# A change to a kernel

A Trainium2 kernel in raw Bass. Each change is traced through the code before it is run; then its result is given, and at the end why.

## The inputs

From the reference program:

~~~python
D_MODEL = 1024
BATCH = 1
SEQ = 256
DEPTH = 1
CHUNK = 64
N_ATTN_HEADS = 8
HEAD_DIM = 64
ATTN_WIDTH = N_ATTN_HEADS * HEAD_DIM
CONV_GROUPS = 8
CONV_WIDTH_CH = 512
CONV_K = 3
Q_BLOCK = 128
FFN_HIDDEN = int(math.ceil(8 * D_MODEL / 3 / 256) * 256)
RMS_EPS = 1e-6
_COLS = [ATTN_WIDTH, ATTN_WIDTH, ATTN_WIDTH, N_ATTN_HEADS,
         CONV_WIDTH_CH, CONV_WIDTH_CH, CONV_WIDTH_CH,
         D_MODEL, D_MODEL]
IN_COLS = sum(_COLS)
_SPLITS = list(np.cumsum(_COLS)[:-1])
MEM_LEN = 256
RET_HEADS = 4
RET_HEAD_DIM = 128
RET_WIDTH = RET_HEADS * RET_HEAD_DIM
DIFF_HEADS = 4
DIFF_HALF_DIM = 64
DIFF_V_DIM = 2 * DIFF_HALF_DIM
DIFF_WIDTH = DIFF_HEADS * DIFF_V_DIM
MIX_WIDTH = RET_WIDTH + DIFF_WIDTH
IN_COLS_2 = 4 * RET_WIDTH + 3 * DIFF_WIDTH
MEM_HEADS = 4
MEM_HEAD_DIM = D_MODEL // MEM_HEADS
D_FF = 2816
CHUNK_2 = 128
EPS = 1e-6
NEG_BIG = -1e30
_drawn_inputs = setup_inputs
def setup_inputs(seed=0):
    out = dict(first_inputs(seed))
    for name, value in second_inputs(seed + 1).items():
        if name != "x":
            out[name + "_2"] = value
    return out
def setup_inputs(seed=0):
    import zlib
    import numpy as np
    out = dict(_drawn_inputs(seed))
    spreads = {}
    factors = {'norm_ffn1_2': 8.0,
     'norm_mix_2': 4.164,
     'ret_norm_2': 8.0,
     'diff_q_norm_2': 8.0,
     'diff_k_norm_2': 8.0,
     'diff_norm_2': 64.0,
     'norm_mem_q_2': 8.0,
     'norm_mem_kv_2': 8.0,
     'mem_q_norm_2': 8.0,
     'mem_k_norm_2': 8.0,
     'norm_ffn2_2': 26.08,
     'norm_out_2': 8.384}
    for name, (base, spread) in spreads.items():
        noise = np.random.default_rng([zlib.crc32(name.encode()), seed]).standard_normal(out[name].shape)
        drawn = base * np.exp(spread * noise) if base else spread * noise
        out[name] = __import__('jax').numpy.asarray(drawn.astype(out[name].dtype))
    for name, factor in factors.items():
        out[name] = (out[name] * factor).astype(out[name].dtype)
    return out
~~~

## The kernel

This version passes the check below. Parts that the changes do not touch are left out, as marked.

~~~python
from contextlib import ExitStack
import concourse.bass as bass
from concourse import mybir
F32 = mybir.dt.float32
F32R = mybir.dt.float32r
ALU = mybir.AluOpType
ACT = mybir.ActivationFunctionType
AX = mybir.AxisListType.X
P = 128
T = 256
D = 1024
KD = D // P
# ... lines 13 to 17 left out
LAM_INIT = 0.2
# ... lines 19 to 22 left out
DQ, DK, DV, RQ, RK, RV, RG = 102, 104, 106, 108, 110, 112, 114
# ... lines 24 to 36 left out
def through_banks(chunks, first=0):
# ... lines 38 to 51 left out
S_FFN0, S_FFN1, S_MIX2, S_MEMQ, S_FFN2, S_OUT = range(6)
LAST = [OUT1 + 4, FFN[0] + FFN_CHUNKS, FFN[1] + FFN_CHUNKS, OUT2 + 4, OUTM + 4, FFN[2] + FFN_CHUNKS]
# ... lines 54 to 66 stand in the diff
            return ctx.enter_context(nc.sbuf_tensor(name, shape, dt))
        def sem(name):
            return ctx.enter_context(nc.semaphore(name))
        def shared(*parts):
            with ExitStack() as turn:
                return [turn.enter_context(nc.sbuf_tensor(name, shape, dt)) for name, shape, dt in parts]
# ... lines 73 to 75 left out
        q_hi, mem_k_lo = sb("q_hi", [P, KD, T], F32R), sb("mem_k_lo", [P, KD, T], F32R)
# ... lines 77 to 83 left out
        act_both = sb("act_both", [P, KD, 2, T], F32R)
        act_hi, act_lo = act_both[:, :, 0, :], act_both[:, :, 1, :]
        mix_hi = sb("mix_hi", [P, KD, T], F32R)
        mix_lo = sb("mix_lo", [P, KD, T], F32R)
        ffn_hi = sb("ffn_hi", [P, 2, T], F32R)
        ffn_lo = sb("ffn_lo", [P, 2, T], F32R)
        last_hi = sb("last_hi", [P, 2, T], F32R)
        last_lo = sb("last_lo", [P, 2, T], F32R)
        rs = sb("rs", [P, T])
        diag = sb("diag", [P, 2, P])
        norms = sb("norms", [P, 100])
        sq_out = sb("sq_out", [P, 512])
        h_sq = sb("h_sq", [P, 2, T])
# ... lines 97 to 111 stand in the diff
        idle = L0[:, 0, :]
        gain_rows = k_T[:, :, :].rearrange("p a b -> p (a b)")
        m_n = gate[:, 8:16, :].rearrange("p a b -> p (a b)").rearrange("p (t d) -> p t d", t=2)
        mem_nat = L1[:, :, :].rearrange("p a b -> p (a b)").rearrange("p (t d) -> p t d", t=2)
# ... lines 116 to 123 stand in the diff
        mem_blocks = v_flat.rearrange("p (k n) -> p k n", k=KD)
        k_flat = k_mem[:, :, :].rearrange("p a b -> p (a b)")
# ... lines 126 to 130 left out
        sel = table[:, 0:4, :].rearrange("p a b -> p (a b)").rearrange("p (h m) -> p h m", h=8)
        sel_r = mix_hi[:, 4:8, :].rearrange("p a b -> p (a b)").rearrange("p (h m) -> p h m", h=8)
# ... lines 133 to 140 stand in the diff
        raw_dq_both = gate[:, 8:12, :].rearrange("p a b -> p (a b)").rearrange("p (k n) -> p k n", k=8)
        k_n = [gate[:, 2 * t:2 * t + 2, :].rearrange("p a b -> p (a b)") for t in range(2)]
        rq_T, rk_T = gate[:, 8:12, :], gate[:, 12:16, :]
        rv_tok = [forget[:, 2 * t:2 * t + 2, :].rearrange("p a b -> p (a b)") for t in range(2)]
# ... lines 145 to 149 left out
        unused = [gate[:, 8:12, :], gate[:, 12:16, :]]
# ... lines 151 to 161 stand in the diff
        last_sums = norms[:, 0:3]
# ... lines 163 to 172 left out
        lam, lam_e, lam_p = small[:, 1:2], small[:, 2:4], small[:, 4:6]
        up_banks, gate_banks = (ctx.enter_context(nc.psum_tensor(n, [P, 2, 512], F32)) for n in ("up_banks", "gate_banks"))
        bank = [x[:, i, :] for x in (up_banks, gate_banks) for i in range(2)]
        bank += [ctx.enter_context(nc.psum_tensor(f"bank{i}", [P, 512], F32))[:, :] for i in range(4, 8)]
        pair = [b.rearrange("p (a t) -> p a t", a=2) for b in bank]
        quad = [b.rearrange("p (a t) -> p a t", a=4) for b in bank]
        UP, SUM, AUX, ACC = 0, 2, 3, 4
        gate_halves, up_halves = (x[:, :, :].rearrange("p m (s t) -> p m t s", s=2) for x in (gate_banks, up_banks))
        SCORES, TURN, VALUES = (ACC, ACC + 1, UP, UP + 1), (ACC + 2, SUM, SUM, UP), (ACC + 3, AUX, AUX, UP + 1)
        TURN_Q = (SUM, AUX, ACC, ACC + 1)
        MEM_TURN = (SUM, AUX, UP, UP + 1)
        DIFF_OUT, RET_OUT = (ACC + 3, SUM), (SUM, AUX)
# ... lines 185 to 188 left out
        const_landed, par_landed = sem("const_landed"), sem("par_landed")
# ... lines 190 to 205 left out
        zeroed, par_turned, par_ready = sem("zeroed"), sem("par_turned"), sem("par_ready")
        x_turned, x_done = sem("x_turned"), sem("x_done")
        act_hi_done, act_lo_done = sem("act_hi_done"), sem("act_lo_done")
        aux_done, aux_free = sem("aux_done"), sem("aux_free")
# ... lines 210 to 215 left out
        rsum_done, rmean_done, rsq_done, rd_done = sem("rsum_done"), sem("rmean_done"), sem("rsq_done"), sem("rd_done")
# ... lines 217 to 223 stand in the diff
        mixhi_done, mixlo_done = sem("mixhi_done"), sem("mixlo_done")
# ... lines 225 to 232 left out
        lam_done, lamx_done = sem("lam_done"), sem("lamx_done")
# ... lines 234 to 239 left out
        dve_step, pool_step = sem("dve_step"), sem("pool_step")
# ... lines 241 to 265 left out
        def parameter_rows(engine, r, n, src, cols=P, at=0):
            engine.dma_start(par_rows[r:r + n, at:at + cols], src).then_inc(par_landed, 16)
        def parameters(engine):
            engine.wait_ge(zeroed, 3)
# ... lines 270 to 297 left out
        def _(sp):
            def slot(c):
                return c % RING
            def free(c):
                if isinstance(c, int) and c < RING:
                    return
                sp.wait_ge(lo_done, c - RING + 1)
# ... lines 305 to 317 left out
            def norm_rows(name):
                sp.dma_start(gain_rows[:, :], a[name][0:1, :].to_broadcast([P, D])).then_inc(rows_landed, 16)
# ... lines 320 to 341 left out
            def x_part(i):
                cols = slice(256 * i, 256 * i + 256)
                sp.dma_start(x_n[:, :, cols], a["x"][0].rearrange("(t p) d -> p t d", p=P)[:, :, cols]).then_inc(x_landed[i], 16)
            def first_weights(i, at, width, done):
                cols = slice(at, at + width)
                sp.dma_start(first_rows_of(stage, i)[:, :, cols],
# ... lines 348 to 354 left out
            x_part(2)
# ... lines 356 to 362 stand in the diff
            rows(V, w_in, 0, 4, 1024, 512, slot(V))
            parameters(sp)
            rows(V + 1, w_in, 512, 4, 1024, 512, slot(V + 1))
            more_parameters(sp)
            for r in range(0, P, 32):
                sp.dma_start(sel[r:r + 32, :, :], a["consts"][0:32, C_END:C_END + 1024].rearrange("p (h m) -> p h m", h=8)
# ... lines 369 to 378 left out
            for i in range(4):
                rows(BR0 + i, a["w_branch"][0, i % 2], 0, 4, 512 * (i // 2), 512, slot(BR0 + i))
                if i == 1:
                    sp.wait_ge(y_done, 4)
                    sp.wait_ge(z_done, 2)
# ... lines 384 to 386 left out
            sp.wait_ge(pv_done, 4)
# ... lines 388 to 394 left out
            sp.wait_ge(m_gained, 4)
            norm_rows("norm_ffn_post")
            def key_blocks(j):
                if j == 0:
                    sp.wait_ge(kscaled_done, 4)
# ... lines 400 to 409 left out
            def diff_query_blocks():
                wait_read(sp, DQ + 1)
# ... lines 412 to 443 left out
        def _(pe):
            def three(dst, w, lo_w, x, lo_x, first, last, group=True):
                pe.matmul(dst, w, x, start=first, stop=False, skip_group_check=not group)
                pe.matmul(dst, w, lo_x, start=False, stop=False, skip_group_check=not group)
                return pe.matmul(dst, lo_w, x, start=False, stop=last, skip_group_check=not group)
# ... lines 449 to 470 left out
            def first_part():
# ... lines 472 to 481 left out
                for k in range(2):
                    for m in range(2):
                        pe.matmul(dst[:, m, :], wl[:, k, m * P:m * P + P], act_hi[:, k, :], start=False, stop=False,
                                  skip_group_check=True)
            def first_queries(i, j, ready, low_ready):
# ... lines 487 to 489 left out
                for k in range(2):
                    pe.wait_ge(act_lo_done, 2 * i + k + 1)
                    for m in range(2):
                        w = wh[:, k, 256 * j + m * P:256 * j + m * P + P]
                        pe.matmul(dst[:, m, :], w, act_hi[:, 2 * i + k, :], start=i == 0 and k == 0 and m == 0, stop=False,
                                  skip_group_check=True)
# ... lines 496 to 537 left out
            def up_blocks(c):
# ... lines 539 to 541 left out
                for m in range(2):
# ... lines 543 to 551 left out
                    for k in range(KD):
                        mm = pe.matmul(bank[UP + m][:, T:2 * T], wl[:, k, ms], act_hi[:, k, :], start=False, stop=k == KD - 1,
                                       skip_group_check=True)
# ... lines 555 to 586 left out
            def factor_rows(i, to):
                pe.wait_ge(diag_done, i + 1)
                for t in range(2):
                    mm = pe.matmul(bank[to][:, t * P:t * P + P], ones, diag[:, t, :], start=True, stop=True)
                mm.then_inc(rows_done, 1)
            def turn_x(n, h):
                for p in (2 * h, 2 * h + 1):
                    for t in range(2):
                        pe.wait_ge(x_done, 4 * n + 2 * h + max(t, p % 2) + 1)
                        for m in range(2):
                            d0 = (2 * p + m) * P
                            mm = pe.transpose(pair[ACC + p][:, m, t * P:t * P + P], x_n[:, t, d0:d0 + P], ident)
                    mm.then_inc(x_turned, 1)
# ... lines 600 to 606 stand in the diff
                    pe.wait_ge(lg_free, first + g - 2)
# ... lines 608 to 621 stand in the diff
                wh = w_hi[:, c % RING, :].rearrange("p (k n) -> p k n", k=2)
                wl = w_lo[:, c % RING, :].rearrange("p (k n) -> p k n", k=2)
                down_product(wh, wl, hid_hi, hid_lo, first, done, cleared, cleared_before, between)
            def down_product(wh, wl, hid_hi, hid_lo, first, done=None, cleared=None, cleared_before=0, between=None, order=range(4)):
                for q in order:
# ... lines 627 to 630 left out
                    ts, ns = slice(q % 2 * P, q % 2 * P + P), slice(512 * (q // 2), 512 * (q // 2) + 512)
# ... lines 632 to 742 left out
            for i in (2, 3):
                hi_ready, lo_ready = ((half_hi_done, 3), (half_lo_done, 3)) if i == 2 else ((hi_done, 4), (lo_done, 4))
# ... lines 745 to 751 stand in the diff
            up_tok(V, act_hi, act_lo, 0)
            pe.wait_ge(par_landed, 16 * 24)
# ... lines 754 to 790 stand in the diff
            def turn_probs(e, tile, src, maps, e0):
# ... lines 792 to 794 left out
                for i in range(4):
                    mm = pe.transpose(quad[ACC + (e - e0) % 4][:, i, :], src(maps + i), ident)
                mm.then_inc(tp_done, 1)
# ... lines 798 to 803 stand in the diff
                turn_probs(e, 1, lambda m: L1[:, m, k0:k0 + P], 4 * (e % 2), 0)
# ... lines 805 to 807 left out
            for b in range(4):
                own = [slice(64 * i, 64 * i + 64) for i in range(2)]
                vs = [slice(b * P + 64 * i, b * P + 64 * i + 64) for i in range(2)]
                for i in range(2):
                    pe.matmul(pair[ACC + b][own[i], 0, :], v_tok[:, 0, vs[i]], p_T0[:, 2 * b + i, :],
# ... lines 813 to 878 left out
            def turn_diff_keys(t):
                pe.wait_ge(kn_done, t + 1)
                aux(A_DK[t])
                for h in range(4):
                    mm = pe.transpose(quad[AUX][:, h, :], k_n[t][:, h * P:h * P + P], ident)
                mm.then_inc(aux_done, 1)
# ... lines 885 to 887 left out
            turn_diff_keys(1)
# ... lines 889 to 899 stand in the diff
            turn_probs(6, 2, lambda m: L0[:, 2 * m, :], 0, 6)
# ... lines 901 to 906 left out
            for t in range(2):
                for h in range(4):
                    hs = slice(h * P, h * P + P)
# ... lines 910 to 921 left out
            for t in range(2):
# ... lines 923 to 925 left out
                else:
                    pe.wait_ge(aux_free, A_DK[1] + 1)
# ... lines 928 to 1036 left out
        def _(act):
            copy, table_exp = ACT.Copy, ACT.Exp
# ... lines 1039 to 1049 left out
            def gained(gains, col, turned, after, blocks=range(KD)):
                for b in blocks:
# ... lines 1052 to 1054 left out
                    act.activation(act_hi[:, b, :], pair[ACC + b // 2][:, b % 2, :], copy,
                                   scale=gains[:, col + b:col + b + 1]).then_inc(act_hi_done, 1)
# ... lines 1057 to 1090 left out
            def feed_forward(f):
# ... lines 1092 to 1095 left out
                def hidden_hi(t, i, after, to):
# ... lines 1097 to 1099 left out
                    act.activation(to, h_T, copy).then_inc(ffn_hi_done, 1)
# ... lines 1101 to 1118 left out
            act.wait_ge(zeroed, 2)
# ... lines 1120 to 1126 left out
            def first_hi(i, at, width, ready, done):
                act.wait_ge(ready, 16)
                cols = slice(at, at + width)
                act.activation(first_rows_of(w_hi, i)[:, :, cols], first_rows_of(stage, i)[:, :, cols], copy).then_inc(done, 1)
# ... lines 1131 to 1145 left out
            first_gained(3)
            deviation(N_X0)
# ... lines 1148 to 1158 stand in the diff
            act.wait_ge(fz_done, 1)
            act.activation(fe, fe, table_exp).then_inc(fexp_done, 1)
            scaled_tok(V, 1, v_tok[:, 1, :], factors[N_X0])
# ... lines 1162 to 1176 stand in the diff
            exps(0, L0, P)
# ... lines 1178 to 1183 left out
            def conv_hi(b):
                act.wait_ge(y_done, b + 1)
                if b == 0:
                    act.wait_ge(aux_done, A_F + 1)
                act.activation(mix_hi[:, b, :], y_T[:, b % 2, :], copy).then_inc(mixhi_done, 1)
            def keep_probs(e, to):
                act.wait_ge(tp_done, e + 1)
                act.activation(to, quad[ACC + (e if e < 6 else e - 6) % 4], copy).then_inc(tp_free, 1)
            hi(16)
# ... lines 1193 to 1198 stand in the diff
            for e in range(2, 4):
# ... lines 1200 to 1208 left out
            act.wait_ge(lg_done, 8)
# ... lines 1210 to 1215 left out
            for b in range(4):
                act.wait_ge(pv_done, b + 1)
                act.activation(mix_hi[:, 4 + b, :], pair[ACC + b][:, 0, :], copy).then_inc(mixhi_done, 1)
# ... lines 1219 to 1233 left out
            def merged_hi(b):
                act.wait_ge(merged_turned, b // 2 + 1)
                act.activation(act_hi[:, b, :], pair[UP + b // 2 % 2][:, b % 2, :], copy).then_inc(act_hi_done, 1)
# ... lines 1237 to 1245 left out
            def key_read(p, t):
                src = token_result(act, MEMK + 2 * p, t)
# ... lines 1248 to 1253 left out
                act.activation(raw_k[:, t, 512 * p:512 * p + 512], src, copy).then_inc(up_free_act, 1)
            for b in range(KD):
# ... lines 1256 to 1261 left out
                act.activation(mix_hi[:, b, :], k_mem[:, b, :], copy,
                               scale=par[:, G_MEMKV + b:G_MEMKV + b + 1]).then_inc(mem_hi_done, 1)
# ... lines 1264 to 1316 left out
            def diff_query_in(t):
                src = token_result(act, DQ, t)
                act.activation(q_sq[t][:, :, :].rearrange("p a b -> p (a b)"), src, ACT.Square).then_inc(dqsq_done, 1)
                act.activation(raw_dq[t], src, copy).then_inc(up_free_act, 1)
            def diff_key_in(t):
                src = token_result(act, DK, t)
# ... lines 1323 to 1363 left out
            def head_sums(bank_, t, to, place, done, function, shift=None):
                for h in range(4):
                    i = slice(4 * t + h, 4 * t + h + 1)
                    bias = 0.0 if shift is None else shift[:, i]
# ... lines 1368 to 1424 left out
            def query_in(p, t):
                src = token_result(act, MEMQ + 2 * p, t)
# ... lines 1427 to 1440 left out
            def mem_exps(h):
                act.wait_ge(max_done, 4 + h + 1)
                for t in range(2):
                    i = 2 * h + t
                    e = act.activation(p_mem[:, i, :], pair[SCORES[h]][:, t, :], table_exp, bias=nmax[:, i:i + 1],
                                       scale=q_f[:, i:i + 1], accum_out=psum_[:, i:i + 1])
# ... lines 1447 to 1530 left out
        def _(dve):
            steps = [0]
            def then(ins):
                steps[0] += 1
                ins.then_inc(dve_step, 1)
                dve.wait_ge(dve_step, steps[0])
# ... lines 1537 to 1561 left out
            def spread(n):
# ... lines 1563 to 1565 left out
                for t in range(2):
                    ins = dve.tensor_scalar(diag[:, t, :], ident, factors[n][:, t:t + 1], None, ALU.mult)
                ins.then_inc(diag_done, 1)
            def residual(s, q, scale=None):
                src, x = quarter(dve, s, q), of_x(x_n, q)
                if scale is None:
                    dve.tensor_tensor(x, src, x, ALU.add).then_inc(x_done, 1)
                else:
                    dve.scalar_tensor_tensor(x, src, scale, x, ALU.mult, ALU.add).then_inc(x_done, 1)
            def after_norm(n, s, rows):
# ... lines 1576 to 1583 left out
                for q in range(4):
                    x, t = of_x(x_n, q), q % 2
                    dve.scalar_tensor_tensor(x, of_x(m_n, q), factors[n][:, t:t + 1], x, ALU.mult, ALU.add).then_inc(x_done, 1)
# ... lines 1587 to 1603 left out
            def softmax_max(tile, L, nk):
                o = 8 * (tile % 2)
                dve.wait_ge(dve_step, steps[0])
                dve.tensor_reduce(nmax[:, o:o + 8], L[:, :, 0:nk], AX, ALU.max, negate=True).then_inc(max_done, 1)
            def inverse_sums(tile):
                o = 8 * (tile % 2)
                dve.wait_ge(exp_done, tile + 1)
                then(dve.reciprocal(prec[:, o:o + 8], psum_[:, o:o + 8]))
                return o
            def read_scores(g, first):
                qt, b = g // 4, g % 4
                nk = P * (qt + 1)
                L = L1 if qt else L0
                dve.wait_ge(lg_done, first + g + 1)
# ... lines 1618 to 1623 stand in the diff
                    else:
                        ins = dve.scalar_tensor_tensor(L[:, m, :], src, diff_f[:, 8 * qt + m:8 * qt + m + 1],
                                                       alibi[:, b, T - nk:T], ALU.mult, ALU.add)
                ins.then_inc(lg_free, 1)
                dve.wait_ge(lg_free, first + g + 1)
            def gate_sum(done):
                dve.wait_ge(used, done)
                dve.tensor_reduce(g_s, gate_halves, AX, ALU.add).then_inc(gate_read, 1)
            def feed_forward(f, extra=None, then_low=None):
                base = FFN[f]
                def gate_part(t, i):
# ... lines 1635 to 1640 left out
                    dve.tensor_tensor(g_s, g_s, over(rs), ALU.mult).then_inc(gate_scaled, 1)
                def silu_part(t, i):
                    dve.wait_ge(silu_done, t + (f * PAIRS + i + 1))
                    dve.tensor_tensor(silu, silu, over(rs), ALU.mult).then_inc(silu_scaled, 1)
                def up_part(t, i, chunk, to=ffn_lo[:, :, :], of=ffn_hi[:, :, :]):
                    n = f * PAIRS + i + 1
                    dve.wait_ge(used, t * 3 + (chunk + 1))
                    dve.tensor_reduce(u_s, up_halves, AX, ALU.add).then_inc(up_read, 1)
# ... lines 1649 to 1652 left out
                    dve.tensor_tensor(to, h_T, of.bitcast(F32), ALU.subtract).then_inc(ffn_lo_done, 1)
# ... lines 1654 to 1678 left out
            dve.tensor_copy(first_gain[:, :], bank[ACC + 2][:, 0:KD]).then_inc(gain_done, 1)
            def first_lo(i, at, width, ready, done):
                dve.wait_ge(*ready)
                cols = slice(at, at + width)
                dve.tensor_tensor(first_rows_of(w_lo, i)[:, :, cols], first_rows_of(stage, i)[:, :, cols],
                                  first_rows_of(w_hi, i)[:, :, cols].bitcast(F32), ALU.subtract).then_inc(done, 1)
            def first_gained(part):
                for m in range(2):
                    b = 2 * part + m
                    dve.wait_ge(act_hi_done, b + 1)
                    dve.scalar_tensor_tensor(act_lo[:, b, :], pair[ACC + m][:, 0, :], first_gain[:, b:b + 1],
                                             act_hi[:, b, :].bitcast(F32), ALU.mult, ALU.subtract).then_inc(act_lo_done, 1)
# ... lines 1691 to 1709 left out
            lo(3)
# ... lines 1711 to 1717 stand in the diff
                dve.wait_ge(first_done, c - Q + 1)
                dve.scalar_tensor_tensor(q_T[:, b:b + 2, :], pair[FIRST_BANKS[c]], 0.125, over(rs), ALU.mult, ALU.mult
                                         ).then_inc(up_free, 1)
            def key_block(b):
# ... lines 1722 to 1725 left out
                dve.tensor_reduce(k_T[:, b, :], bank[FIRST_BANKS[(K + b // 2, b % 2)]].rearrange("p (s t) -> p t s", s=2),
                                  AX, ALU.add).then_inc(up_free, 1)
# ... lines 1728 to 1735 left out
            dve.tensor_tensor(k_T[:, :, :], k_T[:, :, :], over(rs, 4), ALU.mult)
            dve.wait_ge(par_turned, 1)
            dve.tensor_copy(par[:, :], bank[SUM][:, 0:P]).then_inc(par_ready, 1)
            dve.wait_ge(par_ready, 1)
            dve.tensor_tensor(lam_p[0:64, 0:1], par[0:64, LAMQ:LAMQ + 1], par[0:64, LAMK:LAMK + 1], ALU.mult)
            dve.tensor_tensor(lam_p[64:P, 1:2], par[64:P, LAMQ:LAMQ + 1], par[64:P, LAMK:LAMK + 1], ALU.mult
# ... lines 1742 to 1772 stand in the diff
                read_scores(g, 0)
            softmax_max(0, L0, P)
            scaled(HC + 1, hc_T[:, 1, :, :], rs, 13)
# ... lines 1776 to 1780 left out
            def normal(tile, L, nk):
# ... lines 1782 to 1796 left out
            def conv_lo(b):
                dve.wait_ge(mixhi_done, b + 1)
                dve.tensor_tensor(mix_lo[:, b, :], y_T[:, b % 2, :], mix_hi[:, b, :].bitcast(F32), ALU.subtract
# ... lines 1800 to 1803 left out
            normal(1, L1, T)
# ... lines 1805 to 1810 stand in the diff
            conv_lo(2)
# ... lines 1812 to 1815 left out
            for b in range(4):
                dve.wait_ge(mixhi_done, 4 + b + 1)
                dve.tensor_tensor(mix_lo[:, 4 + b, :], pair[ACC + b][:, 0, :], mix_hi[:, 4 + b, :].bitcast(F32),
                                  ALU.subtract).then_inc(mixlo_done, 1)
            lo(21)
            lo(22)
            def merge(j):
                cols = slice(512 * (j // 2), 512 * (j // 2) + 512)
                dve.wait_ge(gates_done, 2 * j + 2)
                for t in range(2):
# ... lines 1826 to 1830 left out
                    dve.tensor_tensor(y, bank[ACC + 2 * (j % 2) + t], y, ALU.mult).then_inc(br_free, 1)
                    if j % 2:
                        dve.wait_ge(br_free, 2 * j + t + 1)
                        dve.tensor_tensor(c, c, y, ALU.add).then_inc(merged, 1)
            def merged_lo(h):
                for b in range(4 * h, 4 * h + 4):
                    dve.wait_ge(act_hi_done, 8 + b // 2 * 2 + 2)
                    dve.tensor_tensor(act_lo[:, b, :], pair[UP + b // 2 % 2][:, b % 2, :], act_hi[:, b, :].bitcast(F32),
                                      ALU.subtract).then_inc(act_lo_done, 1)
# ... lines 1840 to 1853 left out
            for b in range(KD):
# ... lines 1855 to 1857 left out
                dve.scalar_tensor_tensor(mix_lo[:, b, :], k_mem[:, b, :], par[:, G_MEMKV + b:G_MEMKV + b + 1],
                                         mix_hi[:, b, :].bitcast(F32), ALU.mult, ALU.subtract).then_inc(mem_lo_done, 1)
# ... lines 1860 to 1923 left out
            for t in range(2):
                dve.wait_ge(dqsq_done, t + 1)
                ins = dve.tensor_reduce(diff_f[:, 8 * t:8 * t + 8], groups(q_sq[t][:, :, :].rearrange("p a b -> p (a b)")), AX, ALU.add)
# ... lines 1927 to 1954 left out
            def difference(tile, L, nk):
# ... lines 1956 to 1960 left out
                for h in range(4):
                    ins = dve.scalar_tensor_tensor(L[:, 2 * h, 0:nk], L[:, 2 * h + 1, 0:nk], prec[:, o + 2 * h + 1:o + 2 * h + 2],
# ... lines 1963 to 2004 left out
            for t in range(2):
# ... lines 2006 to 2008 left out
                for h in range(4):
                    i = 4 * t + h
                    ins = dve.tensor_scalar(ret_n[:, t, h * P:h * P + P], quad[RET_OUT[t]][:, h, :], ro_mean[:, i:i + 1],
# ... lines 2012 to 2043 left out
            def queries(h):
                dve.wait_ge(q_hi_done, h + 1)
                for i in range(2):
                    ins = dve.scalar_tensor_tensor(q_lo[h][:, i, :], pair[TURN_Q[h]][:, i, :], par[:, MQN + i:MQN + i + 1],
# ... lines 2048 to 2123 left out
            def last_part(part):
                if part:
                    dve.wait_ge(used, LAST[S_OUT])
                    dve.wait_ge(x_done, 4 * S_OUT + 4)
                    x, src = x_n[:, 1, 768:D], gate_banks[:, 0, 0:256]
                else:
                    dve.wait_ge(acc_done, 3 * S_OUT + 4)
                    x, src = x_n[:, 1, 512:D], bank[ACC + 3]
                dve.scalar_tensor_tensor(x, src, 0.5, x, ALU.mult, ALU.add).then_inc(x_done, 1)
# ... lines 2133 to 2141 left out
            def last_bias():
                dve.wait_ge(ssq_done, 4 * N_OUT + 4)
                then(dve.tensor_tensor(last_sums[:, 2:3], square_sums[N_OUT][:, 2:3], last_sums[:, 0:1], ALU.add))
                dve.tensor_scalar(last_sums[:, 2:3], last_sums[:, 2:3], 1.0 / D, EPS, ALU.mult, ALU.add).then_inc(last_bias_done, 1)
# ... lines 2146 to 2171 left out
        def _(pool):
            steps = [0]
            def then(ins):
                steps[0] += 1
                ins.then_inc(pool_step, 1)
                pool.wait_ge(pool_step, steps[0])
            then(pool.memset(ident, 1.0))
            pool.affine_select(ident, ident, [[-1, P]], ALU.is_equal, 0.0, base=0, channel_multiplier=1).then_inc(ident_ready, 1)
# ... lines 2180 to 2188 stand in the diff
                pool.tensor_tensor(zs, zs, hc_T[:, j, :, :], ALU.mult).then_inc(z_done, 1)
            pool.wait_ge(kf_done, 1)
            for h in range(4):
                wait_read(pool, MEMK + h - h % 2 + 1)
                for t in range(2):
                    k = raw_k[:, t, 256 * h:256 * h + 256]
                    ins = pool.tensor_scalar(k, k, k_f[:, 2 * h + t:2 * h + t + 1], None, ALU.mult)
                ins.then_inc(kscaled_done, 1)
# ... lines 2197 to 2201 left out
def constants():
# ... lines 2203 to 2205 left out
    tri = np.concatenate([i[:, None] <= i[None, :], np.ones((P, P))], 1)
    causal = np.where(P + q >= k, 0.0, -1e30)
    sel = (i[:, None, None] == np.arange(8)[None, :, None]) * np.ones((1, 1, P))
# ... lines 2209 to 2230 left out
~~~

## The check

Each version is built for the chip and then run in the instruction-level simulator with its race detector on. The run must end, and the outputs must be finite and agree with the reference within bounds. A version can fail by a data race, a semaphore race, a deadlock, NaN or inf, wrong values, a read of memory that it has not written, or a refusal by the build. The simulator fills memory that was never written with NaN and refuses most reads of bytes that still belong to an earlier tile. The race detector takes semaphore waits and drains, with what follows from them, as order. Queue order serves between TensorE's matmuls and transposes, except in the row-tile case below; on another engine it does not order a compute instruction's write after an earlier compute instruction's read, whatever the distance. It also counts as data races, when nothing orders them, two engines on one PSUM bank and 32-partition quadrant, reads included; two matmuls from different row tiles of one tiling mode into one bank and quadrant; and two Pool instructions in which different Q7 cores both read or both write the same 16 partitions, the cores being counted from each operand's start partition. A wait on an engine's compute instruction covers its earlier compute instructions. Most reads of SBUF or PSUM bytes last written under another tensor's name are refused, padding included.

## Change 1, to the kernel above

~~~diff
--- before.py
+++ after.py
@@ -54,13 +54,13 @@
 BY_TOKENS = [0, 2, 1, 3]
 N_X0, N_MEM, N_POST0, N_FFN0, N_POST1, N_FFN1, N_MIX2, N_MEMQ, N_FFN2, N_OUT = range(10)
 ROWS = [N_X0, N_FFN0, N_FFN1, N_MIX2, N_FFN2]
-A_F, A_LOGF, A_CUM = 0, 1, 2
-A_DK = [3, 4]
-A_BEFORE_FFN = [3, 3, 5]
+A_F = 0
+A_DK = [1, 2]
+A_BEFORE_FFN = [1, 1, 3]
 G_MIX_PRE, G_MIX_POST, G_FFN_PRE, G_FFN_POST = 0, 8, 16, 24
 G_FFN1, G_MIX2, G_MEMQ, G_MEMKV, G_FFN2 = 32, 40, 48, 56, 64
 CONV, RETN, DIFN, MQN, MKN, DQN, DKN, LAMQ, LAMK, BF = 80, 92, 93, 94, 96, 98, 99, 100, 101, 102
-C_ID, C_ONE, C_HALVES, C_TRI, C_CAUSAL, C_END = 0, 128, 256, 384, 640, 896
+C_CAUSAL, C_END = 640, 896
 def build(nc, a, out):
     with ExitStack() as ctx:
         def sb(name, shape, dt=F32):
@@ -97,15 +97,14 @@
         h_std = sb("h_std", [P, 2, T])
         k_T = sb("k_T", [P, 4, T])
         L1 = sb("L1", [P, 8, T])
-        const = sb("const", [P, C_END])
+        ident_, ones_, causal_ = sb("ident", [P, P]), sb("ones", [P, P]), sb("causal", [P, T])
         par_rows = sb("par_rows", [P, P])
         par = sb("par", [P, P])
         first_rows = sb("first_rows", [KD, P])
         first_gain = sb("first_gain", [P, KD])
         wf = sb("wf", [P, KD, 8])
         forget = sb("forget", [P, 4, T])
-        fz, fe, logf = (forget[:, i, :] for i in range(3))
-        logf_tok = sb("logf_tok", [P, 2, P])
+        fz, fe, cum, f_low = (forget[0:64, i, :] for i in range(4))
         c_tok = sb("c_tok", [P, 2, 8])
         small = sb("small", [P, 160])
         eps_t = sb("eps_t", [P, 1])
@@ -116,8 +115,7 @@
         mem_T = q_pad[:, :, :, :].rearrange("p a b t -> p (a b) t")
         p_T0 = mem_T
         p_T1 = k_T[:, :, :].rearrange("p a b -> p (a b)").rearrange("p (m q) -> p m q", m=8)
-        wf_hi = mix_hi[:, 0:4, :].rearrange("p a b -> p (a b)").rearrange("p (k n) -> p k n", k=KD)
-        wf_lo = mix_lo[:, 0:4, :].rearrange("p a b -> p (a b)").rearrange("p (k n) -> p k n", k=KD)
+        wf_both = mix_hi[:, 0:4, :].rearrange("p a b -> p (a b)").rearrange("p (k n) -> p k n", k=KD)
         v_flat = v_mem[:, :, :].rearrange("p a b -> p (a b)")
         gb_T = v_flat[:, 0:1024].rearrange("p (a t) -> p a t", a=4)
         hc_T = v_flat[:, 1024:2048].rearrange("p (j a t) -> p j a t", j=2, a=2)
@@ -133,8 +131,8 @@
         negc = mix_lo[:, 4, :]
         q_T = q_pad[:, 0, :, :]
         dq_blocks, q_by_tokens = (q_pad[:, i, :, :].rearrange("p a b -> p (a b)").rearrange("p (k n) -> p k n", k=8) for i in (1, 0))
-        wf_hi4, wf_lo4 = (w.rearrange("p k (g n) -> p k g n", g=4)[:, :, :, 0:8] for w in (wf_hi, wf_lo))
-        wf4 = wf[:, :, None, :].to_broadcast([P, KD, 4, 8])
+        wf_hi2, wf_lo2 = (wf_both.rearrange("p k (g n) -> p k g n", g=4)[:, :, g:g + 2, 0:8] for g in (0, 2))
+        wf2 = wf[:, :, None, :].to_broadcast([P, KD, 2, 8])
         alibi, decay = table[:, 0:4, :], table[:, 4:8, :]
         k_sq = [gate[:, 4 + 2 * t:6 + 2 * t, :].rearrange("p a b -> p (a b)") for t in range(2)]
         raw_dq = [gate[:, 8 + 2 * t:10 + 2 * t, :].rearrange("p a b -> p (a b)") for t in range(2)]
@@ -151,11 +149,7 @@
         p_mem = L1
         raw_q = gate[:, 8:16, :].rearrange("p a b -> p (a b)").rearrange("p (t n) -> p t n", t=2)
         q_lo = (ffn_hi, ffn_lo, last_hi, last_lo)
-        ident = const[:, C_ID:C_ID + P]
-        ones = const[:, C_ONE:C_ONE + P]
-        halves = const[:, C_HALVES:C_HALVES + P]
-        tri = const[:, C_TRI:C_TRI + T]
-        causal = const[:, C_CAUSAL:C_CAUSAL + T]
+        ident, ones, causal = ident_[:, :], ones_[:, :], causal_[:, :]
         eps = eps_t[:, :]
         raw_k = L1[:, :, :].rearrange("p a b -> p (a b)").rearrange("p (t n) -> p t n", t=2)
         square_sums = [norms[:, 4 * n:4 * n + 4] for n in range(10)]
@@ -217,7 +211,8 @@
         rn_done, rt_done, rhi_done, rlo_done = sem("rn_done"), sem("rt_done"), sem("rhi_done"), sem("rlo_done")
         wf_hi_done, wf_lo_done = sem("wf_hi_done"), sem("wf_lo_done")
         fz_done, fexp_done, fln_done = sem("fz_done"), sem("fexp_done"), sem("fln_done")
-        logf_done, negc_done = sem("logf_done"), sem("negc_done")
+        f_low_done, cum_done, cum_turned = sem("f_low_done"), sem("cum_done"), sem("cum_turned")
+        negc_done, negc_ready, sel_done = sem("negc_done"), sem("negc_ready"), sem("sel_done")
         lg_done, lg_free, max_done, exp_done = sem("lg_done"), sem("lg_free"), sem("max_done"), sem("exp_done")
         max_half = sem("max_half")
         p_done, tp_done, tp_free, pv_done = sem("p_done"), sem("tp_done"), sem("tp_free"), sem("pv_done")
@@ -356,7 +351,7 @@
             x_part(3)
             first_weights(2, 0, 512, half_landed[1])
             first_weights(2, 512, 512, landed[2])
-            sp.dma_start(const[:, P:C_END], a["consts"][:, P:C_END]).then_inc(const_landed, 16)
+            sp.dma_start(causal, a["consts"][:, C_CAUSAL:C_END]).then_inc(const_landed, 16)
             free(3)
             first_weights(3, 0, 1024, landed[0])
             sp.dma_start(wf[:, :, :], w_in.rearrange("(k p) n -> p k n", p=P)[:, :, 1536:1544]).then_inc(wf_landed, 16)
@@ -600,7 +595,31 @@
             def aux(n):
                 if n:
                     pe.wait_ge(aux_free, n)
-            def logits(g, first, bias):
+            def forget_logits():
+                pe.wait_ge(aux_free, A_F + 1)
+                pe.wait_ge(negc_ready, 1)
+                pe.wait_ge(sel_done, 1)
+                banks = [[quad[b][:, j, :] for j in range(4) for b in (SUM, AUX)],
+                         [pair[ACC + 2 * (j // 2) + i][:, j % 2, :] for j in range(4) for i in range(2)]]
+                for qt in range(2):
+                    nk = P * (qt + 1)
+                    for j in range(4):
+                        for i in range(2):
+                            own = slice(64 * i, 64 * i + 64)
+                            pe.matmul(banks[qt][2 * j + i], q_T[own, j, qt * P:qt * P + P], k_T[own, j, 0:nk],
+                                      start=j % (2 if qt else 4) == 0, stop=False, skip_group_check=True)
+                for qt in range(2):
+                    nk = P * (qt + 1)
+                    for j in range(4):
+                        for i in range(2):
+                            own = slice(64 * i, 64 * i + 64)
+                            mm = pe.matmul(banks[qt][2 * j + i], sel_r[own, 2 * j + i, :], negc[own, 0:nk],
+                                           start=False, stop=True, skip_group_check=True)
+                        if qt == 0 and j == 3:
+                            mm.then_inc(lg_done, 4)
+                        elif qt and j % 2:
+                            mm.then_inc(lg_done, 2)
+            def logits(g, first):
                 qt, b = g // 4, g % 4
                 nk = P * (qt + 1)
                 if qt:
@@ -608,14 +627,8 @@
                 for j in (b, b + 1):
                     for i in range(2):
                         own = slice(64 * i, 64 * i + 64)
-                        q = q_T[own, j, qt * P:qt * P + P] if bias else q_by_tokens[own, 4 * qt + j, :]
-                        mm = pe.matmul(pair[ACC + b + i][:, j - b, 0:nk], q,
-                                       k_T[own, j, 0:nk], start=True, stop=not bias)
-                    if bias:
-                        for i in range(2):
-                            own = slice(64 * i, 64 * i + 64)
-                            mm = pe.matmul(pair[ACC + b + i][:, j - b, 0:nk], sel_r[own, 2 * j + i, :],
-                                           negc[own, 0:nk], start=False, stop=True)
+                        mm = pe.matmul(pair[ACC + b + i][:, j - b, 0:nk], q_by_tokens[own, 4 * qt + j, :],
+                                       k_T[own, j, 0:nk], start=True, stop=True)
                 mm.then_inc(lg_done, 2)
             def down(c, hid_hi, hid_lo, first, done=None, cleared=None, cleared_before=0, between=None):
                 pe.wait_ge(lo_done, c + 1)
@@ -745,7 +758,7 @@
                 for j in range(2):
                     first_queries(i, j, hi_ready, lo_ready)
                     if i == 3 and j == 0:
-                        pe.wait_ge(const_landed, 16)
+                        pe.wait_ge(zeroed, 7)
                         factor_rows(0, ACC)
                 for j in range(2):
                     first_keys(i, j, (hi_done, i + 1), (lo_done, i + 1))
@@ -754,37 +767,18 @@
             pe.wait_ge(up_free, FREED[(K, 1)])
             pe.transpose(bank[SUM][:, 0:P], par_rows[:, :], ident).then_inc(par_turned, 1)
             pe.wait_ge(wf_lo_done, 1)
-            aux(A_F)
             for k in range(KD):
-                mm = three(bank[AUX][:, 0:T], wf_hi[:, k, :], wf_lo[:, k, :], act_hi[:, k, :], act_lo[:, k, :],
-                           k == 0, k == KD - 1)
+                mm = pe.matmul(bank[AUX], wf_both[:, k, :], act_both[:, k, :, :].rearrange("p s t -> p (s t)"),
+                               start=k == 0, stop=k == KD - 1)
             mm.then_inc(aux_done, 1)
             up_tok(V, act_hi, act_lo, 1)
-            pe.wait_ge(par_ready, 2)
-            pe.matmul(bank[SUM][:, 0:2], ones, lam_p, start=True, stop=True).then_inc(lam_done, 1)
             up(GB, act_hi, act_lo)
             up(GB + 1, act_hi, act_lo)
-            pe.wait_ge(logf_done, 1)
-            aux(A_LOGF)
-            for t in range(2):
-                mm = pe.transpose(bank[AUX][:, t * P:t * P + P], logf[:, t * P:t * P + P], ident)
-            mm.then_inc(aux_done, 1)
             up(GC, act_hi, act_lo)
-            aux(A_CUM)
-            pe.matmul(bank[AUX][:, 0:8], tri[:, 0:P], logf_tok[:, 0, 0:8], start=True, stop=True)
-            pe.matmul(bank[AUX][:, 8:16], tri[:, P:T], logf_tok[:, 0, 0:8], start=True, stop=False)
-            pe.matmul(bank[AUX][:, 8:16], tri[:, 0:P], logf_tok[:, 1, 0:8], start=False, stop=True)
-            pe.matmul(bank[AUX][:, T:2 * T], logf_tok[:, 0, :], tri, start=True, stop=False)
-            pe.matmul(bank[AUX][:, T + P:2 * T], logf_tok[:, 1, :], tri[:, 0:P],
-                      start=False, stop=True).then_inc(aux_done, 1)
             up(GC + 1, act_hi, act_lo)
             up(HC, act_hi, act_lo)
-            pe.wait_ge(aux_free, A_CUM + 1)
-            for g in (0, 2):
-                logits(g, 0, True)
+            forget_logits()
             up(HC + 1, act_hi, act_lo)
-            for g in (4, 6):
-                logits(g, 0, True)
             up_tok(GATE_C, act_hi, act_lo, 0)
             up_tok(GATE_C, act_hi, act_lo, 1)
             up_tok(GATE_C + 2, act_hi, act_lo, 0)
@@ -798,6 +792,8 @@
             pe.wait_ge(lg_free, 8)
             for e in range(2):
                 turn_probs(e, 0, lambda m: L0[:, m, :], 4 * e, 0)
+            pe.wait_ge(par_ready, 2)
+            pe.matmul(bank[SUM][:, 0:2], ones, lam_p, start=True, stop=True).then_inc(lam_done, 1)
             up_tok(GATE_C + 2, act_hi, act_lo, 1)
             for e in range(2, 6):
                 k0 = P * ((e - 2) // 2)
@@ -889,11 +885,11 @@
             pe.wait_ge(aux_free, A_DK[0] + 1)
             pe.wait_ge(dq_turned, 2)
             for g in (0, 2):
-                logits(g, 8, False)
+                logits(g, 8)
             up(RQ, act_hi, act_lo)
             pe.wait_ge(aux_free, A_DK[1] + 1)
             for g in (4, 6):
-                logits(g, 8, False)
+                logits(g, 8)
             up(RQ + 1, act_hi, act_lo)
             up(RK, act_hi, act_lo)
             pe.wait_ge(lg_free, 16)
@@ -1148,11 +1144,13 @@
             hi(3)
             hi(4)
             act.wait_ge(wf_landed, 16)
-            act.wait_ge(zeroed, 6)
-            act.activation(wf_hi4, wf4, copy).then_inc(wf_hi_done, 1)
+            act.wait_ge(zeroed, 5)
+            act.activation(wf_hi2, wf2, copy).then_inc(wf_hi_done, 1)
             rows_out(N_X0, ACC)
             hi(5)
             hi(6)
+            act.wait_ge(aux_done, A_F + 1)
+            act.activation(f_low, bank[AUX][64:P, 0:T], copy).then_inc(f_low_done, 1)
             hi(7)
             act.wait_ge(r_done, N_X0 + 1)
             scaled_tok(V, 0, v_tok[:, 0, :], factors[N_X0])
@@ -1162,15 +1160,13 @@
             act.wait_ge(fexp_done, 1)
             act.activation(fe, fe, ACT.Ln, bias=1.0).then_inc(fln_done, 1)
             hi(8)
-            act.wait_ge(lam_done, 1)
-            act.activation(lam_e, bank[SUM][:, 0:2], table_exp).then_inc(lamx_done, 1)
+            act.wait_ge(cum_done, 1)
+            act.activation(negc[0:64], cum, copy, scale=-1.0).then_inc(negc_done, 1)
             act.wait_ge(table_landed, 64)
-            act.activation(sel_r, sel, copy)
+            act.activation(sel_r, sel, copy).then_inc(sel_done, 1)
             hi(9)
             hi(10)
             hi(11)
-            act.wait_ge(aux_done, A_CUM + 1)
-            act.activation(negc, bank[AUX][:, T:2 * T], copy, scale=-1.0).then_inc(negc_done, 1)
             hi(12)
             hi(13)
             hi(14)
@@ -1193,6 +1189,8 @@
             conv_hi(0)
             for e in range(2):
                 keep_probs(e, p_T0[:, 4 * e:4 * e + 4, 0:P])
+            act.wait_ge(lam_done, 1)
+            act.activation(lam_e, bank[SUM][:, 0:2], table_exp).then_inc(lamx_done, 1)
             hi(17)
             gate_in(GATE_C, 1, 0)
             gate_in(GATE_C, 1, 1)
@@ -1618,6 +1616,8 @@
                 for i in range(2):
                     m = 2 * b + i
                     src = pair[ACC + b - b % 2 + i][:, b % 2, 0:nk]
+                    if first == 0 and qt == 0:
+                        src = quad[(SUM, AUX)[i]][:, b, :]
                     if first == 0:
                         ins = dve.scalar_tensor_tensor(L[:, m, :], src, c_tok[:, qt, m:m + 1],
                                                        causal[:, T - nk:T], ALU.add, ALU.add)
@@ -1711,7 +1711,7 @@
             lo(4)
             dve.wait_ge(zeroed, 6)
             dve.wait_ge(wf_hi_done, 1)
-            dve.tensor_tensor(wf_lo4, wf4, wf_hi4.bitcast(F32), ALU.subtract).then_inc(wf_lo_done, 1)
+            dve.tensor_tensor(wf_lo2, wf2, wf_hi2.bitcast(F32), ALU.subtract).then_inc(wf_lo_done, 1)
             dve.wait_ge(rs_done, 1)
             def query(c):
                 b = 2 * (c - Q)
@@ -1742,31 +1742,31 @@
                               ).then_inc(par_ready, 1)
             lo(6)
             dve.wait_ge(aux_done, A_F + 1)
-            dve.tensor_tensor(fz, bank[AUX][:, 0:T], rs[:, :], ALU.mult).then_inc(aux_free, 1)
+            dve.wait_ge(f_low_done, 1)
+            then(dve.tensor_tensor(fz, bank[AUX][0:64, 0:T], f_low, ALU.add))
+            dve.tensor_tensor(fz, bank[AUX][0:64, T:2 * T], fz, ALU.add).then_inc(aux_free, 1)
             dve.wait_ge(aux_free, A_F + 1)
-            then(dve.tensor_scalar(fz, fz, par[:, BF:BF + 1], None, ALU.add))
+            then(dve.tensor_tensor(fz, fz, rs[0:64, :], ALU.mult))
+            then(dve.tensor_scalar(fz, fz, par[0:64, BF:BF + 1], None, ALU.add))
             dve.scalar_tensor_tensor(fe, fz, -1.0, fz, ALU.mult, ALU.min).then_inc(fz_done, 1)
+            then(dve.tensor_scalar(f_low, fz, 0.0, None, ALU.min))
             lo(7)
             dve.wait_ge(fln_done, 1)
-            dve.scalar_tensor_tensor(logf, fz, 0.0, fe, ALU.min, ALU.subtract).then_inc(logf_done, 1)
+            then(dve.tensor_tensor_scan(cum, f_low, fe, 0.0, ALU.add, ALU.subtract))
+            turned = dve.transpose(fz[0:32, :], cum[0:32, :])
+            turned.then_inc(cum_done, 1)
             scaled(GB, gb_T[:, 0:2, :], rs, 8)
+            dve.wait_ge(cum_done, 1)
+            for g in range(4):
+                dve.tensor_copy(c_tok[32 * g:32 * g + 32, :, :],
+                                fz[0:32, :].rearrange("p (t g n) -> p t g n", t=2, g=4)[:, :, g, 0:8])
+            dve.wait_ge(negc_done, 1)
+            then(dve.scalar_tensor_tensor(negc[32:64], cum[32:64], -1.0, negc[32:64].bitcast(F32), ALU.mult, ALU.subtract))
+            dve.tensor_copy(negc[64:P], negc[0:64].bitcast(F32)).then_inc(negc_ready, 1)
             scaled(GB + 1, gb_T[:, 2:4, :], rs, 9)
-            dve.wait_ge(lamx_done, 1)
-            then(dve.tensor_tensor(lam, lam_e[:, 1:2], lam_e[:, 0:1], ALU.subtract))
-            then(dve.tensor_scalar(lam, lam, -LAM_INIT, None, ALU.add))
             then(dve.tensor_scalar(par[:, DIFN:DIFN + 1], par[:, DIFN:DIFN + 1], 1.0 - LAM_INIT, None, ALU.mult))
             then(dve.tensor_tensor(par[:, DKN:DKN + 1], par[:, DKN:DKN + 1], par[:, DQN:DQN + 1], ALU.mult))
-            dve.wait_ge(aux_done, A_LOGF + 1)
-            dve.tensor_copy(logf_tok[:, :, :].rearrange("p t q -> p (t q)"), bank[AUX][:, 0:2 * P]).then_inc(aux_free, 1)
             scaled(GC, z_T[:, 0:2, 2:T + 2], rs, 10)
-            dve.wait_ge(aux_done, A_CUM + 1)
-            dve.wait_ge(negc_done, 1)
-            dve.tensor_copy(c_tok[:, :, :].rearrange("p a b -> p (a b)"), bank[AUX][:, 0:16])
-            for r in (slice(32, 64), slice(96, P)):
-                ins = dve.scalar_tensor_tensor(negc[r], bank[AUX][r, T:2 * T], -1.0, negc[r].bitcast(F32),
-                                               ALU.mult, ALU.subtract)
-            ins.then_inc(aux_free, 1)
-            dve.wait_ge(aux_free, A_CUM + 1)
             scaled(GC + 1, z_T[:, 2:4, 2:T + 2], rs, 11)
             scaled(HC, hc_T[:, 0, :, :], rs, 12)
             for g in range(4):
@@ -1805,6 +1805,9 @@
             conv_lo(0)
             conv(1)
             lo(17)
+            dve.wait_ge(lamx_done, 1)
+            then(dve.tensor_tensor(lam, lam_e[:, 1:2], lam_e[:, 0:1], ALU.subtract))
+            then(dve.tensor_scalar(lam, lam, -LAM_INIT, None, ALU.add))
             conv_lo(1)
             conv(2)
             lo(18)
@@ -2180,9 +2183,9 @@
             pool.memset(small[:, :], 0.0).then_inc(zeroed, 1)
             pool.memset(eps_t[:, :], EPS).then_inc(zeroed, 1)
             pool.memset(par_rows[:, :], 0.0).then_inc(zeroed, 1)
-            pool.memset(wf_hi.bitcast(F32), 0.0).then_inc(zeroed, 1)
-            pool.memset(wf_lo.bitcast(F32), 0.0).then_inc(zeroed, 1)
+            pool.memset(wf_both.bitcast(F32), 0.0).then_inc(zeroed, 2)
             pool.memset(z_T[:, :, 0:2], 0.0).then_inc(zeroed, 1)
+            pool.memset(ones, 1.0).then_inc(zeroed, 1)
             for j in range(2):
                 wait_scaled(pool, HC + j)
                 zs = z_T[:, 2 * j:2 * j + 2, 2:T + 2]
~~~

### Trace

1. Hunks in order.
- Constants: `A_F = 0`, `A_DK = [1, 2]`, `A_BEFORE_FFN = [1, 1, 3]`; only `C_CAUSAL, C_END` stay.
- Buffers: `const` splits into `ident`, `ones`, `causal`; `logf_tok` goes; `fz, fe, cum, f_low` are partitions 0-63 of `forget`.
- Views: one `wf_both` in `mix_hi[:, 0:4]`; `wf_hi2` takes groups 0-1, `wf_lo2` groups 2-3.
- Semaphores: `f_low_done`, `cum_done`, `cum_turned`, `negc_ready`, `sel_done`; `logf_done` goes.
- SP: the const DMA now fills only `causal`.
- PE: `forget_logits` in SUM, AUX and ACC to ACC+3; `wait_ge(const_landed, 16)` becomes `wait_ge(zeroed, 7)`; one forget matmul chain; the `lam` matmul moves.
- ACT: `f_low`, `negc[0:64]`, `sel_done`, later `lam_e`.
- DVE: scan, transpose, `c_tok` copies, `negc` copies, later `lam`, new score source.
- Pool: one `wf_both` memset worth 2, and a `ones` memset.

2. `zeroed` count: small 1, eps 2, par_rows 3, `wf_both` 5, `z_T` 6, `ones` 7. ACT waits 5 before `wf_hi2`, DVE waits 6, PE waits 7 before `factor_rows(0, ACC)`. An increment of 2 has a parallel in `mm.then_inc(lg_done, 2)`. Each wait covers its writer.

3. Forget product. Output rows 0-63 hold the hi weights and rows 64-127 the lo weights; columns 0-255 use `act_hi`, 256-511 `act_lo`. N is 512 fp32, exactly one bank. ACT reads rows 64-127 after `aux_done`; DVE waits `f_low_done` and then adds rows 0-63 of both halves. The three terms hi·hi, lo·hi, hi·lo are all summed. The bank is read by one engine at a time.

4. Does ACT waiting on `aux_done` before `hi(7)` close a cycle? PE reaches the forget chain after `up_tok(V, ..., 0)`, `par_landed` and `up_free`. DVE supplies `wf_lo_done` and the key blocks before waiting for `aux_done`, and its `lo(6)` follows ACT's `hi(6)`. No printed wait leads back to `hi(7)`. ACT's `cum_done` wait follows its `fln_done` increment, which is what the scan needs; DVE's `negc_done` wait follows its own `cum_done` increment. No cycle appears.

5. Scan arithmetic: `fe` becomes ln(1+exp(-|z|)), `f_low` becomes min(z, 0). Each step is state + f_low - fe, the cumulative log-sigmoid. The old `f_low` is read under `then`, so its rewrite is ordered; `fz` is read by the `f_low` op, also under `then`, before the transpose rewrites it. `cum` is written under `then` before the transpose reads it.

6. Transpose: the Trainium skill's VectorE page gives independent 32×32 blocks. Thus `fz[p, 32J+n] = cum[n, 32J+p]`. With J = 4t+g, the copy sets `c_tok[32g+p, t, n]` for token 128t+32g+p. First case t=0,g=0 is tokens 0-31; last t=1,g=3 is 224-255. DVE waits `cum_done` before the copies, and the later `then` waits cover them before `read_scores`.

7. `negc`: ACT writes rows 0-63 rounded; DVE turns rows 32-63 into -cum minus the rounded part. Both SBUF inputs start at partition 32. Rows 64-127 copy rows 0-63 after `then`. `sel_r[own, ...]` with K=64 sums hi and lo for each head. PE waits `negc_ready` and `sel_done`, so writers precede the matmul.

8. Score banks. For qt=0, index 2j+i is `quad[SUM or AUX][:, j]`, and DVE reads `quad[(SUM, AUX)[i]][:, b]` with b=j. For qt=1, j=0,1 use ACC+i and j=2,3 use ACC+2+i; DVE's `ACC + b - b % 2 + i` agrees. Start falls at j=0 for qt=0 and at j=0,2 for qt=1, one clear per bank, disjoint columns, then the bias accumulates. i selects the row tile and always a different bank. `lg_done` goes 4, 6, 8; DVE waits g+1. SUM's parameter read by DVE precedes `negc_ready`, and AUX is freed by `aux_free`.

9. `lam` matmul rewrites SUM after `pe.wait_ge(lg_free, 8)`, so the scores there are already read. DVE waits `lamx_done` before using `lam_e`. The printed part closes. The reload of `table` with `alibi` after the `sel` read is in lines left out.

10. `causal`. Writer: `sp.dma_start(causal, ...).then_inc(const_landed, 16)`. First reader: DVE `read_scores(0, 0)`, through `causal[:, T-nk:T]`. What orders them? In the old code PE waited `const_landed` before `factor_rows`, then incremented `lg_done` later, and DVE's `dve.wait_ge(lg_done, first + g + 1)` inherited that. The new PE line waits `zeroed` 7 instead, a Pool count that says nothing of the DMA. The diff adds no `const_landed` wait anywhere; `read_scores` has only its `lg_done` wait before these reads.

11. Can another completion stand in? `free(3)` on SP waits `lo_done`, not this DMA. The later `wf_landed` and `par_landed` count other DMAs issued from SP. The Trainium skill's DMA page says completion is not FIFO per issuing engine, and tells authors to wait on a DMA's own completion semaphore. It does add that an increment lands after earlier writes of that SDMA engine, so a later 16-engine DMA would in practice trail the data; the check's stated orders are semaphore waits and drains, and do not name this one. Left-out lines could hold a second `const_landed` wait, but the passing code needed none beyond PE's.

12. Space shrinks: 3584 bytes of `const` become 2048 per partition, and `logf_tok` goes. The removed AUX uses leave one `aux_free`, matching `A_DK[0] = 1`.

13. Ranking: arithmetic, banks and counts close on printed lines. The one open access is DVE reading `causal` against the SP DMA that writes it, since the only printed wait on `const_landed` was removed. It lacks order on every schedule, whether or not the data arrives early, so the forecast is a data race on `causal` in SBUF, with a left-out wait as the remaining way to pass.

Verdict before the run: it fails with a data race (chance of passing: 30 in 100).

### Result

The version passed the check. It also gave the right result on a Trainium2 chip.

## Why change 1 passed

A near version failed with a data race:

~~~text
RaceCondition: Single-core race (core 0)
READ(forget) without proper synchronization with prior op WRITE(forget) which is DVE instruction #45, but this READ is only synchronized with DVE instructions through #44.
Prior Instruction I-5221 : DVE TensorScalarPtr out=[dt.float32@forget_set+768:[[1024, 64], [1, 256]]] in=[dt.float32@forget_set:[[1024, 64], [1, 256]], 0] op0=AluOpType.min reverse0=False op1=AluOpType.bypass reverse1=False apply_transpose=False is_tensor_scalar_addr=False is_scalar_tensor_tensor=False is_tensor_tensor_scan=False negate_second_output=False 
[cut]
~~~

From that version to this one:

~~~diff
--- before.py
+++ after.py
@@ -616,5 +616,8 @@
                             mm = pe.matmul(banks[qt][2 * j + i], sel_r[own, 2 * j + i, :], negc[own, 0:nk],
                                            start=False, stop=True, skip_group_check=True)
-                        mm.then_inc(lg_done, 1)
+                        if qt == 0 and j == 3:
+                            mm.then_inc(lg_done, 4)
+                        elif qt and j % 2:
+                            mm.then_inc(lg_done, 2)
             def logits(g, first):
                 qt, b = g // 4, g % 4
@@ -1747,5 +1750,5 @@
             then(dve.tensor_scalar(fz, fz, par[0:64, BF:BF + 1], None, ALU.add))
             dve.scalar_tensor_tensor(fe, fz, -1.0, fz, ALU.mult, ALU.min).then_inc(fz_done, 1)
-            dve.tensor_scalar(f_low, fz, 0.0, None, ALU.min)
+            then(dve.tensor_scalar(f_low, fz, 0.0, None, ALU.min))
             lo(7)
             dve.wait_ge(fln_done, 1)
~~~

The easiest place to break is `f_low`. DVE writes it after signalling `fz_done`, and the scan `dve.tensor_tensor_scan(cum, f_low, fe, ...)` reads it. `dve.wait_ge(fln_done, 1)` reaches back through ACT's `Exp` and `Ln` only to the `fe` write, which is older than the `f_low` write. What orders the pair is `then(dve.tensor_scalar(f_low, fz, 0.0, None, ALU.min))`, which increments `dve_step` and waits for it.

The near version lacks that `then`. Its message names the write at `forget_set+768`, which is `f_low` (index 3 at 256 each), as DVE #45, with the read synchronised only through #44. #44 is likely the `fe` write and the reader likely the scan; the message is cut before the reader. The rule comes from the message, and the VectorE page says that AWS's compiler treats a same-engine read-after-write as needing a semaphore. The regrouped `lg_done` counts do not bear on this message.

The `causal` load also holds. Printed order: its DMA, then the `wf` DMA, on SP; ACT waits `wf_landed`, and DVE waits `wf_hi_done` before `read_scores`. The DMA page says an increment lands after all earlier writes of its SDMA engine, and both 128-partition copies use all 16. The detector credits this path. The kernel has no wait on `const_landed`, so the order the detector found must come from such a wait on a later DMA of the same queue.

The trace in hindsight. Steps 10, 11 and 13 went wrong. Step 10 treated the lost `const_landed` wait on PE as the only order for `causal`. Step 11 quoted the strongly ordered increment but wrongly set it aside. Step 13's "lacks order on every schedule" was therefore false.

Step 5 covered the WAR pairs on `f_low` and `fz`, but did not name the riskier pair, the new `f_low` against the scan, nor that `fln_done` alone is too old to cover it. The `then` it quoted does close that pair.

To carry over. When a wait on a DMA is removed, allow for another wait on its semaphore in the lines left out, or for a wait for the full count of a later DMA from the same queue where both copies use all 16 SDMA engines, before calling the load unordered. When a DVE write follows the increment that starts another engine's chain, that chain's return does not cover the write.
